# A change to a kernel

A Trainium2 kernel in Tile for eight cores. Each change is traced through the code before it is run; then its result is given, and at the end why.

## The inputs

From the reference program:

~~~python
D_MODEL = 1024
BATCH = 1
SEQ = 2048
DEPTH = 1
D_MIX = D_MODEL
HG_HEADS = 4
HG_DK = 128
HG_DV = 128
HG_WIDTH = HG_HEADS * HG_DV
HG_CHUNK = 64
SA_HEADS = 4
SA_HEAD_DIM = 64
SA_WIDTH = SA_HEADS * SA_HEAD_DIM
IDX_HEADS = 8
IDX_DIM = 32
IDX_TOPK_MAX = 256
IDX_TOPK_DIV = 4
Q_BLOCK = 128
CV_WIDTH = D_MIX - HG_WIDTH - SA_WIDTH
CV_WIDTH_FILTER = 31
D_FF = 4 * D_MODEL
N_MOD = 6
EPS = 1e-6
NEG_BIG = -1e30
TINY = 1e-30
IN_SIZES = (
    HG_HEADS * HG_DK,
    HG_HEADS * HG_DK,
    HG_WIDTH,
    HG_WIDTH,
    SA_WIDTH,
    SA_WIDTH,
    SA_WIDTH,
    IDX_HEADS * IDX_DIM,
    IDX_DIM,
    IDX_HEADS,
    2 * CV_WIDTH,
)
D_IN = sum(IN_SIZES)
kernel_name = "hymba_hgrn2_dsa_conformer_trunk"
_drawn_inputs = setup_float32
def setup_float32(seed: int = 0) -> dict:
    key = jax.random.key(0)
    ks = jax.random.split(key, 17)
    f32 = jnp.float32
    n = lambda k, shape, s: jax.random.normal(k, shape, f32) * s
    return {
        "x": n(ks[0], (BATCH, SEQ, D_MODEL), 1.0),
        "c": n(ks[1], (BATCH, D_MODEL), 1.0),
        "ada_w": n(ks[2], (DEPTH, D_MODEL, N_MOD * D_MODEL), 0.5 * D_MODEL ** -0.5),
        "ada_b": n(ks[3], (DEPTH, N_MOD * D_MODEL), 0.02),
        "norm_mix_w": 1.0 + n(ks[4], (DEPTH, D_MODEL), 0.05),
        "norm_mlp_w": 1.0 + n(ks[5], (DEPTH, D_MODEL), 0.05),
        "w_in": n(ks[6], (DEPTH, D_MODEL, D_IN), D_MODEL ** -0.5),
        "hg_lb_logits": n(ks[7], (DEPTH, HG_HEADS * HG_DK), 1.0),
        "hg_onorm_w": 1.0 + n(ks[8], (DEPTH, HG_WIDTH), 0.05),
        "cv_w": n(ks[9], (DEPTH, CV_WIDTH_FILTER, CV_WIDTH), CV_WIDTH_FILTER ** -0.5),
        "cv_b": n(ks[10], (DEPTH, CV_WIDTH), 0.02),
        "cv_ln_w": 1.0 + n(ks[11], (DEPTH, CV_WIDTH), 0.05),
        "cv_ln_b": n(ks[12], (DEPTH, CV_WIDTH), 0.02),
        "w_out": n(ks[13], (DEPTH, D_MIX, D_MODEL), D_MIX ** -0.5),
        "mlp_w1": n(ks[14], (DEPTH, D_MODEL, D_FF), D_MODEL ** -0.5),
        "mlp_w2": n(ks[15], (DEPTH, D_FF, D_MODEL), D_FF ** -0.5),
        "final_norm_w": 1.0 + n(ks[16], (D_MODEL,), 0.05),
    }
def setup_float32(seed=0):
    import zlib
    import numpy as np
    out = dict(_drawn_inputs(seed))
    spreads = {}
    factors = {'norm_mix_w': 4.873,
     'hg_onorm_w': 8.0,
     'cv_b': 64.0,
     'cv_ln_w': 64.0,
     'cv_ln_b': 200.0,
     'norm_mlp_w': 8.0}
    for name, (base, spread) in spreads.items():
        noise = np.random.default_rng([zlib.crc32(name.encode()), seed]).standard_normal(out[name].shape)
        drawn = base * np.exp(spread * noise) if base else spread * noise
        out[name] = __import__('jax').numpy.asarray(drawn.astype(out[name].dtype))
    for name, factor in factors.items():
        out[name] = (out[name] * factor).astype(out[name].dtype)
    return out
def setup_inputs():
    return {k: jnp.asarray(v).astype(jnp.bfloat16) for k, v in setup_float32(0).items()}
~~~

## The kernel

This version passes the check below. Parts that the changes do not touch are left out, as marked.

~~~python
import contextlib
import ml_dtypes
import numpy as np
import concourse.bass as bass
from concourse import replica_groups as rgs
from concourse import mybir
F32 = mybir.dt.float32
BF = mybir.dt.bfloat16
ACT = mybir.ActivationFunctionType
ALU = mybir.AluOpType
AX = mybir.AxisListType
NEG = -1e30
EPS = 1e-6
LOG_TINY = -69.07755278982137
N_BIS = 16
GROUPS = [list(range(8))]
QSC = 0.5 * 128 ** -0.5
KEYS = (1024, 2048)
RING = 5
EARLY = 3
SPLIT = (448, 896)
class Timed:
    def __init__(self, eng, name, cost):
        self._eng, self._name, self._cost = eng, name, cost
    def __getattr__(self, fn):
        real = getattr(self._eng, fn)
        if fn in ("dma_start", "partition_id", "snap"):
            return real
        def call(*a, **k):
            o = k["out"] if "out" in k else a[0]
            n = 1
            for d in o.shape[1:]:
                n *= d
            self._cost[self._name] = self._cost.get(self._name, 0.0) + self.estimate(fn, n, o, a, k)
            return real(*a, **k)
        return call
# ... lines 37 to 53 left out
def input_shard_spec():
    cores = ("core_a", "core_b", "hbm")
    return {"ada_b": (None, cores), "ada_w": (None, None, cores)}
def _consts():
    bf = ml_dtypes.bfloat16
    ident = np.eye(128, dtype=np.float32)
# ... lines 60 to 81 left out
def kernel(tc, ins, outs):
    nc = tc.nc
    cost = {}
    V, A = Timed(nc.vector, "DVE", cost), Timed(nc.scalar, "ACT", cost)
    G, T = Timed(nc.gpsimd, "POOL", cost), Timed(nc.tensor, "PE", cost)
    S = nc.sync
# ... lines 88 to 93 left out
    with contextlib.ExitStack() as st:
        cp = st.enter_context(tc.sbuf_pool(name="cp", bufs=1))
        wp = st.enter_context(tc.sbuf_pool(name="wp", bufs=2))
        rp = st.enter_context(tc.sbuf_pool(name="rp", bufs=RING))
        psA = st.enter_context(tc.psum_pool(name="psA", bufs=2))
        psB = st.enter_context(tc.psum_pool(name="psB", bufs=2))
        psC = st.enter_context(tc.psum_pool(name="psC", bufs=2))
        hg_st = contextlib.ExitStack()
        hg = hg_st.enter_context(tc.tile_pool(name="hg", bufs=1, side="right"))
        e1_st = contextlib.ExitStack()
        e1 = e1_st.enter_context(tc.tile_pool(name="e1", bufs=1, side="right"))
        e0_st = contextlib.ExitStack()
        e0 = e0_st.enter_context(tc.sbuf_pool(name="e0", bufs=1))
        def ring(shape, name):
            return rp.tile(shape, BF, name=name, tag="ring")
        def big(name="pa"):
            return psA.tile([128, 1024], F32, name=name, tag="pa")
        def sm(name="pb"):
            return psB.tile([128, 512], F32, name=name, tag="pb")
        def acc(name="pc"):
            return psC.tile([128, 512], F32, name=name, tag="pc")
        def w2k(shape, dt, name):
            return wp.tile(shape, dt, name=name, tag="w2k", bufs=3)
        def lvw(name):
            return wp.tile([128, 4, 256], BF, name=name, tag="lvw", bufs=2)
        def w4k(shape, dt, name):
            return wp.tile(shape, dt, name=name, tag="w4k", bufs=2)
        def junk_v(n):
            return wp.tile([128, n], BF, name="jv", tag="jv", bufs=1)
        def junk_a(n):
            return wp.tile([128, n], BF, name="ja", tag="ja", bufs=1)
        ev_mods = cp.tile([128, 8, 6], F32, name="ev_mods")
        ev_ik = cp.tile([128, 8, 256], BF, name="ev_ik")
        ev_k = cp.tile([128, 8, 512], BF, name="ev_k")
        ev_v = cp.tile([128, 8, 520], BF, name="ev_v")
        ev_s = hg.tile([128, 8, 260], F32, name="ev_s")
        rc_a = hg.tile([128, 8, 128], BF, name="rc_a")
        rc_c = hg.tile([128, 8, 64], BF, name="rc_c")
# ... lines 132 to 135 left out
        def gather(idx, every, mine, c=None):
            c = c or cc
            inc = c.remote_dma_broadcast_einops(every, mine, remote_sem=c.sems[idx], repeat="R p f -> S p R f")
            c.wait_inc(c.sems[idx], inc, acquire=[every])
        def a2a(idx, dst, src):
            inc = cc.remote_dma_broadcast_einops(dst, src, remote_sem=cc.sems[idx], rearrange="R p S f -> S p R f")
            cc.wait_inc(cc.sems[idx], inc, acquire=[dst])
        pid = S.partition_id()
        man = contextlib.ExitStack()
        def after(ins_, on):
            tc.add_manual_dep(ins_.ins, on.ins.name,
                              mybir.DependencyInfo(mybir.DependencyClass.Sync, mybir.DependencyReason.DATA),
                              reason="dma order")
        def rows(a):
            return a.flatten().rearrange("(n p) -> n p", p=128)
        vec = cp.tile([16, 128], BF, name="vec")
        V.memset(vec[:], 0.0)
        vec2 = cp.tile([128, 128], BF, name="vec2")
# ... lines 154 to 156 left out
        cbt = cp.tile([128, 9, 128], BF, name="cbt")
        S.dma_start(out=cbt[:, 0, :], in_=cb_d[:, 0:128])
        ident = cbt[:, 0, :]
        A.dma_start(out=vec2[16:24, :], in_=rows(ins["norm_mix_w"][:, :]))
        A.dma_start(out=vec2[24:32, :], in_=rows(ins["norm_mlp_w"][:, :]))
        A.dma_start(out=vec2[32:34, :], in_=rows(ins["cv_b"][:, :]))
        A.dma_start(out=vec2[34:36, :], in_=rows(ins["cv_ln_w"][:, :]))
        A.dma_start(out=vec2[36:38, :], in_=rows(ins["cv_ln_b"][:, :]))
        A.dma_start(out=vec2[38:100, :], in_=rows(ins["cv_w"][0, :, :]))
# ... lines 166 to 169 left out
        for t in range(2):
            x_ = e0.tile([128, 1024], BF, name=f"xo{t}")
            S.dma_start(out=x_[:], in_=ins["x"][0, bass.ds(pid * 256 + 128 * t, 128), :])
            xo.append(x_)
        xh = e0.tile([32, 1024], BF, name="xh")
        pidh = S.snap((pid * 256 + 2048 - 32) % 2048)
        last = S.dma_start(out=xh[:], in_=ins["x"][0, bass.ds(pidh, 32), :])
        ones1 = cp.tile([128, 1], F32, name="ones1")
        V.memset(ones1[:], 1.0)
        invf = cp.tile([128, 128], F32, name="invf")
        V.memset(invf[:], 1.0 / 256)
        invb = cp.tile([128, 128], BF, name="invb")
        V.memset(invb[:], 1.0 / 256)
        nhalf = cp.tile([128, 8], F32, name="nhalf")
        V.memset(nhalf[:], -0.5)
        def rsq(ms, n, scale, eps, name):
            tt = cp.tile([ms.shape[0], n], F32, name=name + "_t")
            V.tensor_scalar(out=tt[:], in0=ms, scalar1=scale, scalar2=eps, op0=ALU.mult, op1=ALU.add)
            rr = cp.tile([ms.shape[0], n], F32, name=name + "_r")
            G.tensor_tensor(out=rr[:], in0=tt[:], in1=nhalf[0:ms.shape[0], 0:n], op=ALU.pow)
            return rr
        pv = sm("pv")
        T.matmul(pv[:, 0:128], vec[0:16, :], cbt[0:16, 0, :], start=True, stop=True)
        vT = cp.tile([128, 128], F32, name="vT")
        V.tensor_copy(vT[:, 0:16], pv[:, 0:16])
        cth = cp.tile([128, 8], F32, name="cth")
        A.activation(cth[:], vT[:, 0:8], ACT.Tanh, scale=0.5)
        cc1 = cp.tile([128, 8], F32, name="cc1")
        V.scalar_tensor_tensor(out=cc1[:], in0=cth[:], scalar=1.0, in1=vT[:, 0:8], op0=ALU.add, op1=ALU.mult)
        cact = cp.tile([128, 8], BF, name="cact")
        V.tensor_scalar(out=cact[:], in0=cc1[:], scalar1=0.5, scalar2=None, op0=ALU.mult)
# ... lines 201 to 205 left out
        mymod = cp.tile([128, 6], F32, name="mymod")
        V.tensor_tensor(out=mymod[:], in0=pm[:, 0:6], in1=vT[:, 8:14], op=ALU.add)
        gather(0, ev_mods[:], mymod[:])
        hist = []
        def load(dst, src, dep=None, depth=3):
            d = S.dma_start(out=dst, in_=src)
            if dep is not None:
                after(d, dep)
            elif len(hist) >= depth:
                after(d, hist[-depth])
            hist.append(d)
            return d
        wv = ins["w_in"][0, :, :].rearrange("(k p) c -> p k c", p=128)
        win = {}
        def load_win(c0, c1, dep=None):
            w_ = ring([128, 8, c1 - c0], "win")
            m = (c0 + c1) // 2
            load(w_[:, :, 0:m - c0], wv[:, :, c0:m], dep)
            load(w_[:, :, m - c0:], wv[:, :, m:c1], dep)
            win[(c0, c1)] = w_
        def wsl(k, c0, c1):
            for (a0, a1), w_ in win.items():
                if a0 <= c0 and c1 <= a1:
                    return w_[:, k, c0 - a0:c1 - a0]
            raise KeyError((c0, c1))
        wikw = cp.tile([128, 8, 40], BF, name="wikw")
        load(wikw[:], wv[:, :, 3072:3112], last)
        win[(3072, 3112)] = wikw
        w_a = ring([128, 8, 512], "win")
        for h2_ in range(2):
            load(w_a[:, :, 256 * h2_:256 * h2_ + 256], wv[:, :, 2304 + 256 * h2_:2560 + 256 * h2_], last)
        win[(2304, 2816)] = w_a
        xd = []
        xv = ins["x"][0, :, :].rearrange("(s r i) d -> s r i d", r=8, i=32)
        for t in range(2):
            x_ = cp.tile([128, 1024], BF, name=f"xd{t}")
            for s_ in range(4):
                S.dma_start(out=x_[32 * s_:32 * s_ + 32, :],
                            in_=xv[4 * t + s_, bass.ds(pid, 1), :, :].rearrange("o i d -> (o i) d"))
            xd.append(x_)
        w_b = ring([128, 2, 8, 256], "win")
        load(w_b[:, 0, :, :], wv[:, :, 2816:3072])
        load(w_b[:, 1, :, :], wv[:, :, 2048:2304])
        win[(2816, 3072)] = w_b[:, 0, :, :]
        win[(2048, 2304)] = w_b[:, 1, :, :]
        per = cp.tile([128, 24 + N_BIS], F32, name="per")
        S.dma_start(out=per[:], in_=per_d[bass.ds(pid, 1), :, :].rearrange("o p c -> (o p) c"))
        kpos = e0.tile([128, 512], F32, name="kpos")
# ... lines 254 to 256 left out
        onw = hg.tile([128, 512], BF, name="onw")
        S.dma_start(out=onw[:], in_=ins["hg_onorm_w"][:, :].broadcast_to([128, 512]))
        fnw = cp.tile([128, 1024], BF, name="fnw")
        S.dma_start(out=fnw[:], in_=ins["final_norm_w"][None, :].broadcast_to([128, 1024]))
        load_win(1024, 1536)
        load_win(0, 512)
        load_win(3112, 3624)
        load_win(1536, 2048)
        def normed(x_, nm):
            n = x_.shape[0]
            junk = junk_a(1024)
            ms = cp.tile([n, 1], F32, name=f"xms{nm}")
            A.activation(junk[0:n, :], x_[:], ACT.Square, accum_out=ms[:])
            rr = rsq(ms[:], 1, 1.0 / 1024, EPS, f"xr{nm}")
            xs_ = e0.tile([n, 1024], BF, name=f"xs{nm}", tag="xs", bufs=3)
            V.tensor_scalar(out=xs_[:], in0=x_[:], scalar1=rr[:, 0:1], scalar2=None, op0=ALU.mult)
            return xs_
        def transposed(blocks, dst, eng):
            w = dst.shape[2]
            for k2 in range(4):
                px = big("px")
                for j in range(2):
                    o = 512 * j
                    for x_, n in blocks:
                        T.matmul(px[:, o:o + n], x_[:, 128 * (2 * k2 + j):128 * (2 * k2 + j + 1)], cbt[0:n, 0, 0:n],
                                 start=True, stop=True)
                        o += n
                src = px[:].rearrange("p (a b) -> p a b", a=2)[:, :, 0:w]
# ... lines 285 to 288 left out
        def modulated(dst, scaled):
            for k in range(8):
                V.tensor_scalar(out=scaled[:, k, :], in0=dst[:, k, :], scalar1=a1[:, k:k + 1], scalar2=sh1[:, k:k + 1],
                                op0=ALU.mult, op1=ALU.add)
        xs = [normed(xo[0], "o0"), normed(xo[1], "o1"), normed(xh, "h")]
        xT = e0.tile([128, 8, 288], BF, name="xT", tag="xT")
        hT = e1.tile([128, 8, 288], BF, name="hT")
        transposed([(xs[2], 32), (xs[0], 128), (xs[1], 128)], xT, 0)
        pv2 = sm("pv2")
        T.matmul(pv2[:, 0:128], vec2[:], ident, start=True, stop=True)
        V.tensor_copy(vT[:, 16:128], pv2[:, 16:128])
        mod = ev_mods[:].rearrange("p r c -> p (r c)")
        a1 = cp.tile([128, 8], F32, name="a1")
        V.scalar_tensor_tensor(out=a1[:], in0=mod[:, 8:16], scalar=1.0, in1=vT[:, 16:24], op0=ALU.add, op1=ALU.mult)
        a2 = cp.tile([128, 8], F32, name="a2")
        V.scalar_tensor_tensor(out=a2[:], in0=mod[:, 32:40], scalar=1.0, in1=vT[:, 24:32], op0=ALU.add, op1=ALU.mult)
        sh1, sh2 = mod[:, 0:8], mod[:, 24:32]
        modulated(xT, hT)
        def projT(dst, c0, n=128, h_=None, o=32):
            h_ = hT if h_ is None else h_
            for k in range(8):
                T.matmul(dst, wsl(k, c0, c0 + n), h_[:, k, o:], start=(k == 0), stop=(k == 7))
        def projN(dst, h_, t0, c0, c1):
            for k in range(8):
                T.matmul(dst, h_[:, k, t0:t0 + 128], wsl(k, c0, c1), start=(k == 0), stop=(k == 7))
        wik = e1.tile([128, 8, 4, 32], BF, name="wik")
# ... lines 315 to 320 left out
        ik = e1.tile([128, 256], BF, name="ik")
        V.tensor_copy(ik[:], pik[:, 0:256])
        gather(1, ev_ik[:], ik[:])
        kk = e1.tile([128, 512], BF, name="kk")
# ... lines 325 to 329 left out
        hD = e1.tile([128, 8, 256], BF, name="hD")
        xsd = [normed(xd[0], "d0"), normed(xd[1], "d1")]
        dT = e0.tile([128, 8, 256], BF, name="dT")
        transposed([(xsd[0], 128), (xsd[1], 128)], dT, 1)
        modulated(dT, hD)
        iq = cp.tile([128, 2, 256], BF, name="iq")
# ... lines 336 to 342 left out
        wi = cp.tile([128, 16], F32, name="wi")
        V.tensor_scalar(out=wi[:], in0=pw[:, 0:16], scalar1=1.0 / 16, scalar2=None, op0=ALU.mult)
        wdiag = cp.tile([128, 2, 8, 128], BF, name="wdiag")
        for t in range(2):
            for h in range(8):
                V.tensor_scalar(out=wdiag[:, t, h, :], in0=ident, scalar1=wi[:, 8 * t + h:8 * t + h + 1], scalar2=None,
                                op0=ALU.mult)
        vv = e1.tile([128, 2, 4, 65], BF, name="vv")
# ... lines 351 to 356 left out
        qz = cp.tile([128, 4, 256], BF, name="qz")
# ... lines 358 to 364 left out
        mb = [cp.tile([128, KEYS[t]], BF, name=f"mb{t}") for t in range(2)]
# ... lines 366 to 373 left out
        sc = [p2.tile([128, KEYS[t]], F32, name=f"sc{t}") for t in range(2)]
        mx = [cp.tile([128, 4], F32, name=f"mx{t}") for t in range(2)]
        mn = [cp.tile([128, 1], F32, name=f"mn{t}") for t in range(2)]
        lg = hg.tile([128, 4, 256], F32, name="lg")
        kh = hg.tile([128, 4, 256], BF, name="kh")
        qh = hg.tile([128, 4, 256], BF, name="qh")
        vi = hg.tile([128, 2, 512], BF, name="vi")
        gs = hg.tile([128, 2, 512], BF, name="gs")
        hcv = hg.tile([128, 2, 288], BF, name="hcv")
        mi_a = hg.tile([128, 8, 4, 32], BF, name="mi_a")
        mi_c = hg.tile([128, 8, 2, 32], BF, name="mi_c")
        g1b = hg.tile([128, 1024], BF, name="g1b")
        g2b = cp.tile([128, 1024], BF, name="g2b")
        oTd = [cp.tile([128, 8, 128], BF, name=f"oTd{t}") for t in range(2)]
        thr = [cp.tile([128, 1], F32, name=f"thr{t}") for t in range(2)]
        amz = [hg.tile([128, 4, 128], BF, name=f"amz{t}") for t in range(2)]
        for t in range(2):
            G.memset(amz[t][:], 0.0)
        wtap = [ring([128, 31, 128], "wtap") for _ in range(2)]
        wout = []
        Gc = lg
        p3 = None
        lg0 = hid = more = fin = h2 = None
        lg0_st = contextlib.ExitStack()
        x1 = {}
        def flat(t_):
            return t_[:].rearrange("p a b -> p (a b)")
        def proj():
            ab = w4k([128, 1024], F32, "ab")
            pps = []
            for hp in range(2):
                pp = acc("pp")
                for j in range(2):
                    projT(pp[:, 256 * j:256 * (j + 1)], 512 + 256 * hp + 128 * j)
                    yield ("i", 1.1)
                hs = slice(512 * hp, 512 * (hp + 1))
                A.activation(ab[:, hs], pp[:], ACT.Abs)
                A.activation(ab[:, hs], ab[:, hs], ACT.Exp, scale=-1.0)
# ... lines 412 to 416 left out
            for hp in range(2):
                hs = slice(512 * hp, 512 * (hp + 1))
                V.scalar_tensor_tensor(out=flat(lg)[:, hs], in0=pps[hp][:], scalar=0.0, in1=ab[:, hs], op0=ALU.min,
                                       op1=ALU.subtract)
                V.tensor_tensor(out=lk[:, hs], in0=flat(lg)[:, hs], in1=pps[hp][:], op=ALU.subtract)
                yield ("i", 1.0)
            V.tensor_scalar(out=flat(lg), in0=flat(lg), scalar1=LOG_TINY, scalar2=None, op0=ALU.max)
            A.activation(flat(kh), lk[:], ACT.Exp)
            yield ("i", 0.5)
            for h in range(4):
                V.tensor_tensor_scan(lg[:, h, :], ones1[:].broadcast_to([128, 256]), lg[:, h, :], 0.0, ALU.mult, ALU.add)
                yield ("i", 0.6)
            yield ("s", "scan")
# ... lines 430 to 436 left out
            for hp in range(2):
# ... lines 438 to 444 left out
                V.scalar_tensor_tensor(out=flat(qh)[:, 512 * hp:512 * (hp + 1)], in0=th[:], scalar=1.0, in1=pp[:],
                                       op0=ALU.add, op1=ALU.mult)
                yield ("i", 0.1)
            yield ("s", "q")
            for b in range(2):
# ... lines 450 to 456 left out
                V.scalar_tensor_tensor(out=hcv[:, b, :], in0=th[:, 0:288], scalar=1.0, in1=pp[:, 0:288],
                                       op0=ALU.add, op1=ALU.mult)
                V.tensor_scalar(out=hcv[:, b, 0:32], in0=hcv[:, b, 0:32], scalar1=per[:, 8:9], scalar2=None, op0=ALU.mult)
                yield ("i", 0.1)
            yield ("s", "cu")
            for t in range(2):
# ... lines 463 to 467 left out
                yield 0.1
                V.scalar_tensor_tensor(out=gs[:, t, :], in0=th[:], scalar=1.0, in1=pp[:], op0=ALU.add, op1=ALU.mult)
                G.tensor_tensor(out=gs[:, t, :], in0=gs[:, t, :], in1=onw[:], op=ALU.mult)
                yield ("i", 0.1)
            nonlocal lg0
            e1_st.close()
            lg0 = lg0_st.enter_context(tc.tile_pool(name="lg0", bufs=2, side="right"))
            yield ("s", "proj")
        def local_state():
            yield ("w", "scan")
            sbs = hg.tile([128, 260], F32, name="sbs")
# ... lines 479 to 482 left out
            ke = hg.tile([128, 4, 256], BF, name="ke", tag="ke")
            A.activation(ke[:], kd[:], ACT.Exp)
            yield 0.2
            V.tensor_tensor(out=ke[:], in0=ke[:], in1=kh[:], op=ALU.mult)
            yield 0.2
            ktok = hg.tile([128, 2, 512], BF, name="ktok", tag="ktok")
            for t in range(2):
                pp = sm("pp")
                for h in range(4):
                    T.matmul(pp[:, 128 * h:128 * (h + 1)], ke[:, h, 128 * t:128 * (t + 1)], ident, start=True, stop=True)
                A.copy(ktok[:, t, :], pp[:])
                yield ("i", 0.6)
# ... lines 495 to 497 left out
            for h in range(4):
                hs = slice(128 * h, 128 * (h + 1))
                for t in range(2):
                    T.matmul(pst[:, hs], ktok[:, t, hs], vi[:, t, hs], start=(t == 0), stop=(t == 1))
# ... lines 502 to 504 left out
        def index_scores():
            pend = None
            def sums(t, kc, rels):
                pd = sm("pd")
                for h in range(8):
                    T.matmul(pd[:], wdiag[:, t, h, :], rels[h // 2][:, 512 * (h % 2):512 * (h % 2) + 512], start=(h == 0),
                             stop=(h == 7))
                V.tensor_tensor_reduce(out=sc[t][:, 512 * kc:512 * (kc + 1)], in0=pd[:],
                                       in1=mb[t][:, 512 * kc:512 * (kc + 1)], scale=1.0, scalar=NEG,
                                       op0=ALU.add, op1=ALU.max, accum_out=mx[t][:, kc:kc + 1])
                if kc == 0:
                    jk = junk_v(256)
                    V.tensor_scalar(out=jk[:], in0=pd[:, 0:256], scalar1=1.0, scalar2=None, op0=ALU.mult, op1=ALU.min,
                                    accum_out=mn[t][:])
            for t, kc in ((0, 0), (0, 1), (1, 0), (1, 1), (1, 2), (1, 3), (2, 0)):
                rels = []
                for hh in range(4):
                    if t < 2:
                        rel = p2.tile([128, 1024], BF, name="rel", tag="rel", bufs=5)
                        rels.append(rel)
                        ps = big("ps")
                        for j in range(2):
                            h = 2 * hh + j
                            rg = 32 * (h % 4)
                            T.matmul(ps[:, 512 * j:512 * (j + 1)], iq[rg:rg + 32, h // 4, 128 * t:128 * (t + 1)],
                                     ev_ik[rg:rg + 32, 2 * kc:2 * kc + 2, :].rearrange("p a b -> p (a b)"),
                                     start=True, stop=True)
                        if hh != 1:
                            A.activation(rel[:], ps[:], ACT.Relu)
# ... lines 534 to 543 left out
        def bisect(t):
# ... lines 545 to 549 left out
            hi = cp.tile([128, 1], F32, name=f"hi{t}")
            V.tensor_reduce(out=hi[:], in_=mx[t][:, 0:nk], axis=AX.X, op=ALU.max)
            lo = mn[t]
            rg_ = cp.tile([128, 1], F32, name=f"rg{t}")
            V.tensor_tensor(out=rg_[:], in0=hi[:], in1=lo[:], op=ALU.subtract)
            tm = cp.tile([128, 1], F32, name=f"tm{t}")
            V.scalar_tensor_tensor(out=tm[:], in0=rg_[:], scalar=0.499, in1=lo[:], op0=ALU.mult, op1=ALU.add)
            steps = cp.tile([128, N_BIS], F32, name=f"steps{t}")
            V.tensor_scalar(out=steps[:], in0=per[:, 24:24 + N_BIS], scalar1=rg_[:], scalar2=None, op0=ALU.mult)
            yield 0.1
            for i in range(N_BIS):
                jd = junk_v(nd)
                ja = junk_a(na)
                cd = wp.tile([128, 1], F32, name="cd", tag=f"cd{t}", bufs=2)
                ca = wp.tile([128, 1], F32, name="ca", tag=f"ca{t}", bufs=2)
                A.activation(ja[:], sc[t][:, nd:n], ACT.Sign, scale=-1.0, bias=tm[:], accum_out=ca[:])
                V.tensor_scalar(out=jd[:], in0=sc[t][:, 0:nd], scalar1=tm[:], scalar2=None, op0=ALU.is_ge, op1=ALU.add,
                                accum_out=cd[:])
                yield 0.2
                u = wp.tile([128, 1], F32, name="u", tag=f"u{t}", bufs=2)
                V.scalar_tensor_tensor(out=u[:], in0=cd[:], scalar=2.0, in1=ca[:], op0=ALU.mult, op1=ALU.subtract)
                g_ = wp.tile([128, 1], F32, name="g_", tag=f"g{t}", bufs=2)
                V.tensor_scalar(out=g_[:], in0=u[:], scalar1=512.0 - na, scalar2=0.5, op0=ALU.is_ge, op1=ALU.subtract)
                V.scalar_tensor_tensor(out=tm[:], in0=g_[:], scalar=steps[:, i:i + 1], in1=tm[:], op0=ALU.mult,
                                       op1=ALU.add)
                yield 0.3
            V.scalar_tensor_tensor(out=thr[t][:], in0=steps[:, N_BIS - 1:N_BIS], scalar=-0.5, in1=tm[:], op0=ALU.mult,
                                   op1=ALU.add)
            V.tensor_scalar(out=mb[t][:], in0=sc[t][:], scalar1=thr[t][:], scalar2=NEG, op0=ALU.is_lt, op1=ALU.mult)
            if t:
# ... lines 580 to 584 left out
        def attention(t):
# ... lines 586 to 589 left out
            ob = cp.tile([128, 256], BF, name=f"ob{t}")
            def scores(h):
                mxh = wp.tile([128, 2], F32, name="mxh", tag=f"mxh{t}", bufs=2)
                lgt = []
                for kc in range(nh):
                    pl = big("pl")
                    for j in range(2):
                        c4 = 2 * kc + j
                        T.matmul(pl[:, 512 * j:512 * (j + 1)], qz[:, h, 128 * t:128 * (t + 1)],
                                 ev_k[:, 2 * c4:2 * c4 + 2, 256 * (h // 2):256 * (h // 2) + 256],
                                 start=True, stop=True)
                    if t:
                        l_ = p2b.tile([128, 1024], F32, name="lgt", tag="lgt", bufs=4)
                    else:
                        l_ = lg0.tile([128, 1024], F32, name="lgt0", tag="lgt0", bufs=2)
                    V.tensor_tensor_reduce(out=l_[:], in0=pl[:], in1=mb[t][:, 1024 * kc:1024 * (kc + 1)], scale=1.0,
                                           scalar=NEG, op0=ALU.add, op1=ALU.max, accum_out=mxh[:, kc:kc + 1])
                    lgt.append(l_)
                    yield ("i", 1.2)
                nm = wp.tile([128, 1], F32, name="nm", tag=f"nm{t}", bufs=2)
# ... lines 610 to 612 left out
            def pv(h, pTs):
                pov = sm("pov")
                for half in range(nh):
                    for k8 in range(8):
                        kb = 8 * half + k8
                        c0 = 260 * (kb % 2) + 65 * h
                        T.matmul(pov[:, 0:65], pTs[half][:, k8, :], ev_v[:, kb // 2, c0:c0 + 65],
                                 start=(kb == 0), stop=(kb == 8 * nh - 1))
                rs = wp.tile([128, 1], F32, name="rs", tag=f"rs{t}", bufs=2)
                V.reciprocal(rs[:], pov[:, 64:65])
                V.tensor_scalar(out=ob[:, 64 * h:64 * (h + 1)], in0=pov[:, 0:64], scalar1=rs[:], scalar2=None,
                                op0=ALU.mult)
            cur = yield from scores(0)
            prev = None
            for h in range(4):
                lgt, nm = cur
                pTs, prs = [], []
                for half in range(nh):
                    pr = wp.tile([128, 8, 128], BF, name="pr", tag="pr", bufs=2)
                    A.activation(pr[:].rearrange("p a b -> p (a b)"), lgt[half][:], ACT.Exp, scale=0.125, bias=nm[:])
                    prs.append(pr)
                    yield ("i", 0.3)
                if h < 3:
                    cur = yield from scores(h + 1)
                for half in range(nh):
                    pr = prs[half]
                    plt = big("plt")
                    for k8 in range(8):
                        T.matmul(plt[:, 128 * k8:128 * (k8 + 1)], pr[:, k8, :], ident, start=True, stop=True)
                    pT = wp.tile([128, 8, 128], BF, name="pT", tag="pT", bufs=2)
                    if half or (t == 0 and h % 2):
                        V.tensor_copy(pT[:].rearrange("p a b -> p (a b)"), plt[:])
                    else:
# ... lines 646 to 653 left out
            for b in range(2):
                T.matmul(pp[:, 128 * b:128 * (b + 1)], ob[:, 128 * b:128 * (b + 1)], ident, start=True, stop=True)
            V.tensor_copy(oTd[t][:, 4:6, :], pp[:, 0:256].rearrange("p (h i) -> p h i", h=2))
            yield 0.1
            yield ("s", f"A{t}")
        def taps():
            for i in range(62):
                G.tensor_scalar(out=wtap[i // 31][:, i % 31, :], in0=ident, scalar1=vT[:, 38 + 2 * (i % 31) + i // 31:39 + 2 * (i % 31) + i // 31],
                                scalar2=0.5, op0=ALU.mult, op1=ALU.mult)
                if i % 4 == 3:
                    yield 0.0
            yield ("s", "taps")
        def conv():
            yield ("w", "cu")
            yield ("w", "taps")
            lnh = cp.tile([128, 4], F32, name="lnh")
            V.tensor_scalar(out=lnh[:], in0=vT[:, 34:38], scalar1=0.5, scalar2=None, op0=ALU.mult)
            yc = hg.tile([128, 2, 256], F32, name="yc")
# ... lines 672 to 686 left out
            ysq = w2k([128, 2, 256], BF, "ysq")
            A.activation(ysq[:], yc[:], ACT.Square)
            yield 0.2
            pva = sm("pva")
            for b in range(2):
                T.matmul(pva[:, 0:256], invb[:], ysq[:, b, :], start=(b == 0), stop=(b == 1))
            yr = hg.tile([128, 256], F32, name="yr")
            V.tensor_scalar(out=yr[:], in0=pva[:, 0:256], scalar1=EPS, scalar2=None, op0=ALU.add)
            yield 0.2
            A.activation(yr[:], yr[:], ACT.Ln)
            A.activation(yr[:], yr[:], ACT.Exp, scale=-0.5)
            yield 2.6
            V.tensor_tensor(out=yc[:], in0=yc[:], in1=yr[:, None, :].broadcast_to([128, 2, 256]), op=ALU.mult)
            for b in range(2):
                V.tensor_scalar(out=yc[:, b, :], in0=yc[:, b, :], scalar1=lnh[:, b:b + 1],
                                scalar2=lnh[:, 2 + b:3 + b], op0=ALU.mult, op1=ALU.add)
            yield 0.1
            ysg = w2k([128, 2, 256], F32, "ysg")
            A.activation(ysg[:], yc[:], ACT.Tanh)
            yield 0.2
            for b in range(2):
                V.scalar_tensor_tensor(out=mi_c[:, :, b, :], in0=ysg[:, b, :].rearrange("p (r i) -> p r i", r=8),
                                       scalar=1.0, in1=yc[:, b, :].rearrange("p (r i) -> p r i", r=8),
                                       op0=ALU.add, op1=ALU.mult)
            yield ("s", "conv")
        ws = {}
        levels = (64, 32, 16, 8, 4, 2, 1, 128)
        def hgrn_weights():
            yield ("w", "q")
            yield ("w", "scan")
            for li, s in enumerate(levels):
                nb = 256 // (2 * s)
                def vw(t_):
                    return t_[:].rearrange("p h (b two s) -> p (h b) two s", two=2, s=s)
                if li >= 2:
                    yield ("w", f"m{li - 2}")
                gv = vw(Gc)
                ref = gv[:, :, 0, s - 1:s].broadcast_to([128, 4 * nb, s])
                d = w4k([128, 4, 256], F32, "lvd")
                dv = vw(d)
                G.tensor_tensor(out=dv[:, :, 1, :], in0=gv[:, :, 1, :], in1=ref, op=ALU.subtract)
                G.tensor_tensor(out=dv[:, :, 0, :], in0=ref, in1=gv[:, :, 0, :], op=ALU.subtract)
                yield 0.2
                e = w2k([128, 4, 256], BF, "lve")
                A.activation(e[:], d[:], ACT.Exp)
                yield 0.2
                ev = vw(e)
                w = lvw("lvw")
                wv_ = vw(w)
                V.tensor_tensor(out=wv_[:, :, 1, :], in0=ev[:, :, 1, :], in1=vw(qh)[:, :, 1, :], op=ALU.mult)
                G.tensor_tensor(out=wv_[:, :, 0, :], in0=ev[:, :, 0, :], in1=vw(kh)[:, :, 0, :], op=ALU.mult)
                ws[s] = w
                yield 0.2
                yield ("s", f"w{s}")
        po = []
        def hgrn_intra():
            yield ("w", "q")
            yield ("w", "proj")
            po.extend([acc("po0"), acc("po1")])
            started = [False, False]
            pend = []
            def flush():
                am, t, vt_ = pend.pop(0)
                for h in range(4):
                    hs = slice(128 * h, 128 * (h + 1))
                    T.matmul(po[t][:, hs], am[:, h, :], vi[:, vt_, hs], start=not started[t] and h == 0, stop=False,
                             skip_group_check=True)
                started[t] = True
            for li, s in enumerate((0,) + levels):
                if s:
                    yield ("w", f"w{s}")
                    lo = hi = ws[s]
                else:
                    lo, hi = kh, qh
                mi = 7 if s == 0 else li - 1
                for t in range(2):
                    if s == 128 and t == 0:
                        continue
                    pA_ = sm("pA_")
                    for h in range(4):
                        if s == 128:
                            T.matmul(pA_[:, 128 * h:128 * (h + 1)], lo[:, h, 0:128], lo[:, h, 128:256], start=True,
                                     stop=True)
                        else:
                            ts_ = slice(128 * t, 128 * (t + 1))
                            T.matmul(pA_[:, 128 * h:128 * (h + 1)], lo[:, h, ts_], hi[:, h, ts_], start=True, stop=True)
                    pAv = pA_[:].rearrange("p (h i) -> p h i", h=4)
                    if s == 128:
                        am = wp.tile([128, 4, 128], BF, name="am", tag="am", bufs=3)
                        A.copy(am[:], pAv)
                        pend.append((am, 1, 0))
                    elif s >= 32:
                        for b in range(64 // s):
                            lo_, hi_ = slice(64 * b, 64 * b + s), slice(64 * b + s, 64 * b + 2 * s)
                            A.copy(amz[t][lo_, :, hi_], pAv[lo_, :, hi_])
                        if s == 32:
                            pend.append((amz[t], t, t))
                    else:
                        am = wp.tile([128, 4, 128], BF, name="am", tag="am", bufs=3)
                        V.tensor_tensor(out=am[:], in0=pAv, in1=cbt[:, None, 1 + mi, :].broadcast_to([128, 4, 128]),
                                        op=ALU.mult)
                        pend.append((am, t, t))
                    if len(pend) > 1:
                        flush()
                    yield ("i", 0.7)
                if s:
                    yield ("s", f"m{li - 1}")
            while pend:
                yield 0.1
                flush()
            yield ("s", "intra")
        def hgrn_state():
# ... lines 799 to 801 left out
            gl = cp.tile([128, 8, 4], F32, name="gl")
            V.tensor_tensor(out=gl[:], in0=ev_s[:, :, 256:260],
                            in1=per[:, 12:20, None].broadcast_to([128, 8, 4]), op=ALU.mult)
            sfx = cp.tile([128, 8, 4], F32, name="sfx")
            V.memset(sfx[:, 7, :], 0.0)
            for j in range(6, -1, -1):
                V.tensor_tensor(out=sfx[:, j, :], in0=sfx[:, j + 1, :], in1=gl[:, j + 1, :], op=ALU.add)
            yield 0.2
            cj = cp.tile([128, 8, 4], F32, name="cj")
            A.activation(cj[:], sfx[:], ACT.Exp)
            eg = hg.tile([128, 4, 256], BF, name="eg", tag="ke")
# ... lines 813 to 817 left out
            sinb = hg.tile([128, 512], BF, name="sinb", tag="sinb")
            for h in range(4):
                hs = slice(128 * h, 128 * (h + 1))
                es = slice(64 * h, 64 * h + 64)
                dj = w2k([128, 7, 128], BF, "dj")
                for j in range(7):
                    if j < 5:
                        G.tensor_scalar(out=dj[:, j, :], in0=ident, scalar1=cj[:, j, h:h + 1], scalar2=1.0, op0=ALU.mult,
                                        op1=ALU.mult)
                    else:
                        V.tensor_scalar(out=dj[:, j, :], in0=ident, scalar1=cj[:, j, h:h + 1], scalar2=None, op0=ALU.mult)
                yield 0.1
                pin = sm("pin")
# ... lines 831 to 836 left out
            for t in range(2):
                for h in range(4):
                    hs = slice(128 * h, 128 * (h + 1))
                    T.matmul(po[t][:, hs], eg[:, h, 128 * t:128 * (t + 1)],
                             sinb[:, hs], start=False, stop=(h == 3), skip_group_check=True)
            yield 0.1
            ssq = cp.tile([128, 8], F32, name="ssq")
            for t in range(2):
                for h in range(4):
                    jk2 = junk_a(128)
                    A.activation(jk2[:], po[t][:, 128 * h:128 * (h + 1)], ACT.Square,
                                 accum_out=ssq[:, 4 * t + h:4 * t + h + 1])
            yield 0.1
            rr = rsq(ssq[:], 8, 4.0 / 128, 4 * EPS / QSC ** 2, "or")
            yield 1.2
            oa = []
            for t in range(2):
                oa.append(hg.tile([128, 512], BF, name=f"oa{t}"))
                for h in range(4):
                    hs = slice(128 * h, 128 * (h + 1))
                    V.scalar_tensor_tensor(out=oa[t][:, hs], in0=po[t][:, hs],
                                           scalar=rr[:, 4 * t + h:4 * t + h + 1], in1=gs[:, t, hs], op0=ALU.mult,
                                           op1=ALU.mult)
                yield 0.1
            for t in range(2):
                pp = sm("pp")
                for h in range(4):
                    T.matmul(pp[:, 128 * h:128 * (h + 1)], oa[t][:, 128 * h:128 * (h + 1)], ident, start=True, stop=True)
                A.copy(mi_a[:, 4 * t:4 * t + 4, :, :].rearrange("p r b i -> p b r i"),
                       pp[:].rearrange("p (b r i) -> p b r i", b=4, r=4))
                yield ("i", 0.1)
            yield 0.1
            yield ("w", "conv")
            a2a(6, rc_c[:], mi_c[:].rearrange("p r b i -> p r (b i)"))
            a2a(5, rc_a[:], mi_a[:].rearrange("p r b i -> p r (b i)"))
            yield 4.0
            ca_ = rc_c[:].rearrange("p (t r) (b i) -> p t b r i", t=2, b=2)
            aa_ = rc_a[:].rearrange("p (t r) (b i) -> p t b r i", t=2, b=4)
            for t in range(2):
                G.tensor_copy(oTd[t][:, 6:8, :].rearrange("p b (r i) -> p b r i", r=4), ca_[:, t])
                G.tensor_copy(oTd[t][:, 0:4, :].rearrange("p b (r i) -> p b r i", r=4), aa_[:, t])
            yield ("w", "gates")
            yield ("w", "A0")
            lg0_st.close()
            col.close()
            hg_st.close()
            fin = st.enter_context(tc.tile_pool(name="fin", bufs=1, side="right"))
            hid = fin.tile([128, 32, 256], BF, name="hid")
            more = [fin.tile([128, 8, 512], BF, name=f"more{i}") for i in range(2)]
            yield ("s", "state")
        def gates():
            modb = cp.tile([128, 48], BF, name="modb")
            V.tensor_copy(modb[:], mod)
            for off, dst in ((16, g1b), (40, g2b)):
                for half in range(2):
                    pg = sm("pg")
                    for b4 in range(4):
                        b = 4 * half + b4
                        T.matmul(pg[:, 128 * b4:128 * (b4 + 1)],
                                 modb[:, off + b:off + b + 1].broadcast_to([128, 128]), ident, start=True, stop=True)
                    A.copy(dst[:, 512 * half:512 * half + 512], pg[:])
                    yield ("i", 1.0)
            yield ("w", "conv")
            yield ("w", "w1")
            for q in range(2):
                w_ = ring([128, 4, 1024], "wout")
                load(w_[:], ins["w_out"][0, 512 * q:512 * (q + 1), :].rearrange("(k p) c -> p k c", p=128))
                wout.append(w_)
            yield 4.0
            for q in range(2):
                for k in range(4):
                    G.tensor_tensor(out=wout[q][:, k, :], in0=wout[q][:, k, :], in1=g1b[:], op=ALU.mult)
                    yield 0.0
            yield ("s", "gates")
        w1v = ins["mlp_w1"][0, :, :].rearrange("(k p) c -> p k c", p=128)
        w2v = ins["mlp_w2"][0, :, :].rearrange("(k p) c -> p k c", p=128)
        def mlp_in(t):
            nonlocal h2
            yield ("w", "state")
            yield ("w", f"A{t}")
            if t:
                yield ("w", "H0")
            else:
                h2 = fin.tile([128, 2, 8, 128], BF, name="h2")
            px1 = [acc("px1") for _ in range(2)]
            for half in range(2):
                cs = slice(512 * half, 512 * (half + 1))
                T.matmul(px1[half][:], ident, xd[t][:, cs], start=True, stop=False)
                for k in (6, 7, 0, 1, 2, 3, 4, 5):
                    T.matmul(px1[half][:], oTd[t][:, k, :], wout[k // 4][:, k % 4, cs], start=False, stop=(k == 5))
                yield ("i", 2.4)
            yield 0.0
            yield ("s", f"P{t}")
            yield 0.1
            ms = cp.tile([128, 2], F32, name=f"m2s{t}")
            x1[t] = fin.tile([128, 1024], F32, name=f"x1{t}")
            for half in range(2):
                jk = junk_a(512)
                A.activation(jk[:], px1[half][:], ACT.Square, accum_out=ms[:, half:half + 1])
                V.tensor_copy(x1[t][:, 512 * half:512 * half + 512], px1[half][:])
            yield 0.1
            ms1 = cp.tile([128, 1], F32, name=f"m1s{t}")
            V.tensor_tensor(out=ms1[:], in0=ms[:, 0:1], in1=ms[:, 1:2], op=ALU.add)
            rr = rsq(ms1[:], 1, 1.0 / 1024, EPS, f"m2r{t}")
            yield 0.5
            x1s = w2k([128, 1024], BF, "x1s")
            V.tensor_scalar(out=x1s[:], in0=x1[t][:], scalar1=rr[:, 0:1], scalar2=None, op0=ALU.mult)
            yield 0.1
            for half in range(2):
                pt = sm("pt")
                for k4 in range(4):
                    k = 4 * half + k4
                    T.matmul(pt[:, 128 * k4:128 * (k4 + 1)], x1s[:, 128 * k:128 * (k + 1)], ident, start=True, stop=True)
                for k4 in range(4):
                    k = 4 * half + k4
                    src = pt[:, 128 * k4:128 * (k4 + 1)]
                    dst = h2[:, t, k, :]
                    if k % 2 == 0:
                        V.tensor_scalar(out=dst, in0=src, scalar1=a2[:, k:k + 1], scalar2=sh2[:, k:k + 1],
                                        op0=ALU.mult, op1=ALU.add)
                    else:
                        A.activation(dst, src, ACT.Identity, scale=a2[:, k:k + 1], bias=sh2[:, k:k + 1])
                yield ("i", 0.3)
            yield 0.1
            yield ("s", f"H{t}")
        def mlp():
            yield ("w", "state")
            w1 = []
            def fetch_w1(q):
                w1.append(more[q - 3] if q in (3, 4) else ring([128, 8, 512], "w1"))
                load(w1[q][:], w1v[:, :, 512 * q:512 * (q + 1)])
            def up(q, t, eng):
                pz = sm("pz")
                for jj in range(4):
                    for k in range(8):
                        T.matmul(pz[:, 128 * jj:128 * (jj + 1)], w1[q][:, k, 128 * jj:128 * (jj + 1)], h2[:, t, k, :],
                                 start=(k == 0), stop=(k == 7))
                rl = w2k([128, 512], BF, "rl")
                A.activation(rl[:], pz[:], ACT.Relu)
                rv = rl[:].rearrange("p (a b) -> p a b", a=4)
                eng.tensor_tensor(out=hid[:, 4 * q:4 * q + 4, 128 * t:128 * (t + 1)], in0=rv, in1=rv, op=ALU.mult)
# ... lines 978 to 987 left out
            evo = p3.tile([128, 8, 1024], BF, name="evo")
            evq = [p3.tile([128, 8, 256], BF, name=f"evq{i}") for i in range(4)]
            omq = [p3.tile([128, 256], BF, name=f"omq{i}") for i in range(4)]
# ... lines 991 to 994 left out
            def part(i):
                return w2v[:, 8 * (i % 4):8 * (i % 4) + 8, 512 * (i // 4):512 * (i // 4) + 512]
# ... lines 997 to 1003 left out
            for q in range(EARLY, 8):
                for j2 in range(2):
                    pz = sm("pz")
                    for j in range(2):
                        jj = 2 * j2 + j
                        for k in range(8):
                            T.matmul(pz[:, 256 * j:256 * (j + 1)].rearrange("p (t c) -> p t c", t=2),
                                     w1[q][:, k, 128 * jj:128 * (jj + 1)], h2[:, :, k, :],
                                     start=(k == 0), stop=(k == 7))
                    rl = w2k([128, 512], BF, "rl")
# ... lines 1014 to 1018 left out
                if q in (3, 4):
                    load(more[q - 3][:], part(q + 2))
            w2 = {5: more[0], 6: more[1]}
            pf = [[acc("pf") for _ in range(2)], None]
# ... lines 1023 to 1026 left out
            ms2 = [cp.tile([128, 3], F32, name=f"m3s{t}") for t in range(2)]
            def fetch(i):
                w2[i] = ring([128, 8, 512], "w2")
                load(w2[i][:], part(i))
            def down(t, i, first, last):
                lhs = [hid[:, 8 * (i % 4) + j, 128 * t:128 * (t + 1)] for j in range(8)]
# ... lines 1033 to 1043 left out
            def resid(t, c0, n, i):
                cs = slice(c0, c0 + n)
                ps = pq[c0 // 256] if n == 256 else pf[t][c0 // 512][:, 0:512]
                V.tensor_tensor(out=x2[t][:, cs], in0=ps, in1=g2b[:, cs], op=ALU.mult)
                V.tensor_tensor(out=x2[t][:, cs], in0=x2[t][:, cs], in1=x1[t][:, cs], op=ALU.add)
                jk = junk_a(512)
                A.activation(jk[:, 0:n], x2[t][:, cs], ACT.Square, accum_out=ms2[t][:, i:i + 1])
            def to_first(om):
                for arm in tc.SwitchCoreId([mybir.EngineType.Pool], n=128):
                    rank = arm.logical % 8
                    pa = [rgs.logical_to_physical_core_id(arm.logical - rank + r) for r in range(8)]
                    masks = [rgs.get_dma_mask_from_physical(p, pa[0]) for p in pa]
                    for i in range(4):
                        c2.remote_dma(evq[i][:, rank, :], om[i][:], remote_sem=c2.sems[1 + i], pid=pa[0] % 8,
                                      routing_id=arm.pa.rid, dma_engine_mask=masks[rank])
                    if rank == 0:
                        for i in range(4):
                            c2.wait_inc(c2.sems[1 + i], sum(bin(m).count("1") for m in masks), acquire=[evq[i][:]])
            def send(t):
                ms3 = cp.tile([128, 1], F32, name=f"m4s{t}")
                V.tensor_tensor(out=ms3[:], in0=ms2[t][:, 0:1], in1=ms2[t][:, 1:2], op=ALU.add)
                if t:
                    V.tensor_tensor(out=ms3[:], in0=ms3[:], in1=ms2[t][:, 2:3], op=ALU.add)
                rr = rsq(ms3[:], 1, 1.0 / 1024, EPS, f"m3r{t}")
                ov = out[0, :, :].rearrange("(s r i) d -> s i r d", r=8, i=32)
# ... lines 1069 to 1075 left out
                else:
                    for i in range(4):
                        cs = slice(256 * i, 256 * (i + 1))
                        V.scalar_tensor_tensor(out=omq[i][:], in0=x2[t][:, cs], scalar=rr[:, 0:1], in1=fnw[:, cs],
                                               op0=ALU.mult, op1=ALU.mult)
                    to_first(omq)
# ... lines 1082 to 1096 left out
            resid(1, 512, 512, 0)
            down(1, 0, False, True)
            send(1)
        man.close()
# ... lines 1101 to 1136 left out
~~~

## The check

Each version is built for the chip and then run in the instruction-level simulator with its race detector on. The run must end, and the outputs must be finite and agree with the reference within bounds. A version can fail by a data race, a semaphore race, a deadlock, NaN or inf, wrong values, a read of memory that it has not written, or a refusal by the build. The simulator fills memory that was never written with NaN and refuses most reads of bytes that still belong to an earlier tile. Tile gives a tile its slot at its first write; tiles of one tag take their slots in the order in which the code first writes them, while other ready work may be reordered; a deadlock over slots is found when the kernel is built.

## Change 1, to the kernel above

~~~diff
--- before.py
+++ after.py
@@ -734,11 +734,11 @@
                 w = lvw("lvw")
                 wv_ = vw(w)
                 V.tensor_tensor(out=wv_[:, :, 1, :], in0=ev[:, :, 1, :], in1=vw(qh)[:, :, 1, :], op=ALU.mult)
-                G.tensor_tensor(out=wv_[:, :, 0, :], in0=ev[:, :, 0, :], in1=vw(kh)[:, :, 0, :], op=ALU.mult)
+                held[s] = G.tensor_tensor(out=wv_[:, :, 0, :], in0=ev[:, :, 0, :], in1=vw(kh)[:, :, 0, :], op=ALU.mult)
                 ws[s] = w
                 yield 0.2
                 yield ("s", f"w{s}")
-        po = []
+        po, held = [], {}
         def hgrn_intra():
             yield ("w", "q")
             yield ("w", "proj")
@@ -903,10 +903,6 @@
                 load(w_[:], ins["w_out"][0, 512 * q:512 * (q + 1), :].rearrange("(k p) c -> p k c", p=128))
                 wout.append(w_)
             yield 4.0
-            for q in range(2):
-                for k in range(4):
-                    G.tensor_tensor(out=wout[q][:, k, :], in0=wout[q][:, k, :], in1=g1b[:], op=ALU.mult)
-                    yield 0.0
             yield ("s", "gates")
         w1v = ins["mlp_w1"][0, :, :].rearrange("(k p) c -> p k c", p=128)
         w2v = ins["mlp_w2"][0, :, :].rearrange("(k p) c -> p k c", p=128)
@@ -921,9 +917,8 @@
             px1 = [acc("px1") for _ in range(2)]
             for half in range(2):
                 cs = slice(512 * half, 512 * (half + 1))
-                T.matmul(px1[half][:], ident, xd[t][:, cs], start=True, stop=False)
                 for k in (6, 7, 0, 1, 2, 3, 4, 5):
-                    T.matmul(px1[half][:], oTd[t][:, k, :], wout[k // 4][:, k % 4, cs], start=False, stop=(k == 5))
+                    T.matmul(px1[half][:], oTd[t][:, k, :], wout[k // 4][:, k % 4, cs], start=(k == 6), stop=(k == 5))
                 yield ("i", 2.4)
             yield 0.0
             yield ("s", f"P{t}")
@@ -932,8 +927,10 @@
             x1[t] = fin.tile([128, 1024], F32, name=f"x1{t}")
             for half in range(2):
                 jk = junk_a(512)
-                A.activation(jk[:], px1[half][:], ACT.Square, accum_out=ms[:, half:half + 1])
-                V.tensor_copy(x1[t][:, 512 * half:512 * half + 512], px1[half][:])
+                cs = slice(512 * half, 512 * half + 512)
+                V.tensor_tensor(out=x1[t][:, cs], in0=px1[half][:], in1=g1b[:, cs], op=ALU.mult)
+                V.tensor_tensor(out=x1[t][:, cs], in0=x1[t][:, cs], in1=xd[t][:, cs], op=ALU.add)
+                A.activation(jk[:], x1[t][:, cs], ACT.Square, accum_out=ms[:, half:half + 1])
             yield 0.1
             ms1 = cp.tile([128, 1], F32, name=f"m1s{t}")
             V.tensor_tensor(out=ms1[:], in0=ms[:, 0:1], in1=ms[:, 1:2], op=ALU.add)
~~~

### Trace

1. The hunks, in order.
   - Hunk 1: the Pool multiply in `hgrn_weights` is unchanged except that its handle is stored in `held[s]`.
   - Hunk 2: `po, held = [], {}` creates that dict.
   - Hunk 3: in `gates`, the eight Pool multiplies `wout[q][:, k, :] * g1b` go, with their `yield 0.0`. This touches two tiles of tag `ring` and `g1b`.
   - Hunk 4: in `mlp_in`, the `ident`/`xd` matmul that opened each `px1` group goes. `start` becomes `k == 6`.
   - Hunk 5: the evacuation of `px1` becomes a VectorE multiply by `g1b`, a VectorE add of `xd[t]`, and an ACT square from `x1`.

2. Is `held` bound when it is used? `hgrn_weights` is a generator, and its body contains `yield ("w", "q")` before the loop. The name is a closure over `kernel`, bound by `po, held = [], {}` right after the definition, before any generator can be driven past that point. Keys are 64, 32, 16, 8, 4, 2, 1, 128, each stored once. No printed line reads `held`, so it adds no edge. This closes.

3. Does the PSUM group still start correctly? The loop order is 6, 7, 0, 1, 2, 3, 4, 5. The first trip (k=6) has `start=True`, the middle trips have neither flag, and the last (k=5) has `stop=True`. Each `px1[half]` is [128, 512] fp32, 2048 bytes, one bank, so no second group shares it. The Trainium skill's PSUM page says the first matmul of a group clears the written-bits over its bank and overwrites; that is now the k=6 matmul. Closed by `start=(k == 6)`.

4. Is the arithmetic the same? Before: x + sum over k of oT · (wout · g1), where `g1b` scales the output columns `cs`. After: (sum of oT · wout) · g1b[cs] + xd[cs]. The column scale factors out, so the value is the same with fewer bf16 roundings. The square now reads `x1[t][:, cs]`, the full residual, and `accum_out` still fills `ms[:, 0:1]` and `ms[:, 1:2]`. `cs` is 0:512, then 512:1024. No value fault appears.

5. Are the new operands legal? The multiply has one PSUM input (`px1`) and one SBUF input (`g1b`), with an fp32 SBUF output; the PSUM page allows one PSUM tensor input on VectorE. The add has two SBUF inputs starting at partition 0, the same quadrant. `junk_a(512)` is unchanged. ACT reading `x1` after a VectorE write is a dependency on a tile, which Tile tracks. This place holds.

6. What does removing the Pool block take away? The `wout` DMA is now followed directly by PE reads, and those reads depend on the DMA writes through the same tile. The old multiplies also read `g1b`, and they stood before `yield ("s", "gates")`. `hgrn_state` has `yield ("w", "gates")` ahead of its closes, so formerly every reader of `g1b` was traced before those closes.

7. Where does `g1b` live now that its read has moved? The line is `g1b = hg.tile([128, 1024], BF, name="g1b")`, 2048 bytes per partition, while its neighbour is `g2b = cp.tile(...)`. `hg` is a right-side pool on `hg_st`. `hgrn_state` ends with:
   `lg0_st.close()`, `col.close()`, `hg_st.close()`,
   `fin = st.enter_context(tc.tile_pool(name="fin", bufs=1, side="right"))`,
   `yield ("s", "state")`.
   `mlp_in(t)` begins with `yield ("w", "state")`. So both reads of `g1b`, for t=0 and t=1, are traced after `hg` is closed and after `fin` has been opened over that space. The change moves no declaration and no close.

8. Does `fin` really take those bytes? The printed `fin` tiles are `hid` 32·256·2 = 16384, `more` 2 · 8192 = 16384, `h2` 2·8·128·2 = 4096 and `x1` 2 · 4096 = 8192, together 45056 bytes. The printed `hg` tiles include `ev_s` 8320, `lg` 4096, `rc_a`, `kh`, `qh`, `vi`, `gs`, `mi_a` and `g1b` at 2048 each, and several more, some 40 KiB or above. `hg` was the first right-side pool and `fin` replaces it at that edge, so the two cover largely the same range. Exact offsets are not visible.

9. What happens to the first new multiply, t=0, half=0? It is `V.tensor_tensor(out=x1[t][:, cs], in0=px1[half][:], in1=g1b[:, cs], op=ALU.mult)`. Its output is the first write to `x1[0]`, so this instruction needs the slot for `x1[0]` in `fin`. Space of `fin` is obtained from what `hg` gave up, and a tile's release depends on all its accessors. This multiply is now an accessor of `g1b`, as are the three after it for half=1 and for t=1. If `fin` waits for `hg` to be released, `x1[0]` waits for the release of `g1b`, and that release waits for the very instruction that needs `x1[0]`. That is a cycle of one instruction.

10. Can the cycle open if release is tile by tile rather than pool by pool? Then the bytes under `g1b` belong to one or two of `hid`, `more`, `h2`, `x1`. Under `x1[0]` the self-wait stands. Under `h2` at t=0, `h2` is written from `x1s`, which lies before the t=1 reads of `g1b`, and `yield ("w", "H0")` puts t=1 after it: `h2` for t=0 would wait for a later reader. Under `more`, only a load is delayed, and the consumers of that load in `mlp` are partly left out. The cycle is thus very likely but not fixed by offsets alone.

11. What if the release counts only accessors traced before the close? Then `fin` writes, for instance `load(w1[q][:], ...)` into `more`, may land on `g1b`, and the multiply reads bytes that belong to another tile: a stale read. A builder check on a closed pool's tile would be a refusal. Either way no line keeps `g1b` alive past `hg_st.close()`.

12. Weighing. Hunks 1, 2 and 4 hold, as do the operands and arithmetic of hunk 5. The fault is the life of `g1b`: its reads moved behind `hg_st.close()`. With releases that depend on all accessors, the first write of `x1[0]` waits on space that its own read of `g1b` keeps occupied, and the build would find this before any run. A read of reused bytes is the second possibility, a refusal the third. The forecast is a deadlock over space between `hg` and `fin`.

Verdict before the run: it deadlocks (chance of passing: 4 in 100).

### Result

The version deadlocked.

~~~text
concourse.bass_interp.DeadlockException: Deadlock detected!
Tile w1_2549 (needed by I-2550, InstDMACopy from kernel.py::211) is waiting for a slot of tag 'ring' of pool 'rp' (bufs=5); all of that tag's slots are held by w1_2128, w1_2130, w1_2132, wout_1958, wout_1960.
Tile px1_2368 (needed by I-2370, InstMatmult from kernel.py::35) is waiting for a slot of tag 'pc' of pool 'psC' (bufs=2); all of that tag's slots are held by px1_2089, px1_2090.
Tile pT_2226 (needed by I-2227, InstTensorCopy from kernel.py::35) is waiting for a slot of tag 'pT' (without tag= or offset=, a tile's tag is its name) of pool 'wp' (bufs=2); all of that tag's slots are held by pT_2167, pT_2178.
Tile pl_2264 (needed by I-2265, InstMatmult from kernel.py::35) is waiting for a slot of tag 'pa' of pool 'psA' (bufs=2); all of that tag's slots are held by plt_2217, plt_2228.
If the tiles on a line above must be live at the same time, raise bufs= for their tag or give some of them another tag.
Core 0, ins I-2081, BassTilePoolBoundary (release boundary of pool hg) from kernel.py::882 deadlocked waiting for instruction I-2110, InstTensorTensor from kernel.py::35 to complete in instruction I-2081
Core 0, ins I-2081, BassTilePoolBoundary (release boundary of pool hg) from kernel.py::882 deadlocked waiting for instruction I-2114, InstTensorTensor from kernel.py::35 to complete in instruction I-2081
Core 0, ins I-2082, BassTilePoolBoundary (alloc boundary of pool fin) from kernel.py::883 deadlocked waiting for instruction I-2081, BassTilePoolBoundary (release boundary of pool hg) from kernel.py::882 to complete in instruction I-2082
Core 0, ins I-2110, InstTensorTensor from kernel.py::35 deadlocked waiting for instruction I-2082, BassTilePoolBoundary (alloc boundary of pool fin) from kernel.py::883 to complete in instruction I-2110
[cut]
~~~

## Trying a fix

Steps 7 and 9 found it: `g1b` lives in `hg`, but is read after `hg_st.close()`. I-2081, the release of `hg`, waits for I-2110 and I-2114; I-2082, the allocation of `fin`, waits for I-2081; I-2110 waits for I-2082. The message is cut; its slot lines follow from this cycle.

~~~diff
--- before.py
+++ after.py
@@ -257,6 +257,5 @@
         onw = hg.tile([128, 512], BF, name="onw")
         S.dma_start(out=onw[:], in_=ins["hg_onorm_w"][:, :].broadcast_to([128, 512]))
-        fnw = cp.tile([128, 1024], BF, name="fnw")
-        S.dma_start(out=fnw[:], in_=ins["final_norm_w"][None, :].broadcast_to([128, 1024]))
+        fnw = cp.tile([128, 1024], BF, name="fnw", tag="gf")
         load_win(1024, 1536)
         load_win(0, 512)
@@ -383,5 +382,5 @@
         mi_a = hg.tile([128, 8, 4, 32], BF, name="mi_a")
         mi_c = hg.tile([128, 8, 2, 32], BF, name="mi_c")
-        g1b = hg.tile([128, 1024], BF, name="g1b")
+        g1b = cp.tile([128, 1024], BF, name="g1b", tag="gf")
         g2b = cp.tile([128, 1024], BF, name="g2b")
         oTd = [cp.tile([128, 8, 128], BF, name=f"oTd{t}") for t in range(2)]
@@ -1022,4 +1021,5 @@
             pf[1] = [pb[:, 0:512], pb[:, 512:1024]]
             x2 = [w4k([128, 1024], F32, "x2") for _ in range(2)]
+            S.dma_start(out=fnw[:], in_=ins["final_norm_w"][None, :].broadcast_to([128, 1024]))
             ms2 = [cp.tile([128, 3], F32, name=f"m3s{t}") for t in range(2)]
             def fetch(i):
~~~

With `g1b` in `cp`, the release of `hg` no longer waits for the multiplies. Sharing one 2048-byte slot with `fnw` adds nothing to `cp`. The `fnw` load now follows the loop that reads both halves of `h2`, hence all reads of `g1b`, and precedes both `send` calls. The risk is a left-out earlier read of `fnw`, or a second fault that the deadlock hid; both seem small. Chance of passing: 84 in 100.

The patched version passed the check.

The run confirms that the build and the simulator accept the patched version, which was not run on a chip. The patch cures the fault and keeps the whole change. It gives up the early load of `fnw`, which now waits for the last reads of `g1b`; the move to `cp` was not tested without the shared slot. "precedes both `send` calls" is partly a guess: only `send(1)` is printed. "its slot lines follow from this cycle" is only likely.

## Why change 1 failed

The deciding rule comes from the message: the release boundary of a pool waits also for accessors traced after the close, and the alloc boundary of the pool opened in its place waits for that release. By default, an instruction that reads a tile of the old pool and writes one of the new can therefore never start. Before the change, the reads of `g1b` stood before `yield ("s", "gates")`, which `hgrn_state` awaits ahead of `hg_st.close()`.

On a chip. The build stops while the instructions are being ordered, so no program exists and nothing reaches a chip.

The trace in hindsight. Step 9 decided it, with step 7 supplying the order of close, open and read. Step 9 says "a cycle of one instruction"; the cycle also runs through the two pool boundaries. Step 11's "no line keeps `g1b` alive past `hg_st.close()`" holds only under its premise that a release counts accessors traced before the close, and the message refutes that premise. Release goes by pool boundary, so the doubt of step 10 over which tile of `fin` lies over `g1b` does not matter. The sum 45056 of step 8 recounts correctly. The stale read and the refusal of steps 11 and 12 did not occur. The patched version still reads `g1b` in `mlp_in`, but from `cp`, a pool that is not closed there.

To carry over. When a change moves a read of a tile to a later point, check whether that tile's pool is closed first and whether the moved instruction writes a tile of a pool opened after that close in its place, or waits, directly or through others, for an instruction that does.
